# A change to a kernel

A Trainium2 kernel in raw Bass. Each change is traced through the code before it is run; then its result is given, and at the end why.

## The inputs

From the reference program:

~~~python
D_MODEL = 1024
BATCH = 1
SEQ = 256
DEPTH = 1
DEC_BATCH = 8
DEC_SEQ = 1
PAST_LEN = 2048
PAGE_SIZE = 128
LRU_WIDTH = D_MODEL
LRU_BLOCKS = 8
LRU_BLOCK = LRU_WIDTH // LRU_BLOCKS
CONV_WIDTH = 4
LRU_C = 8.0
RET_HEADS = 4
RET_DK = D_MODEL // RET_HEADS
RET_DV = 2 * RET_DK
RET_CHUNK = 128
ROPE_BASE = 10000.0
MEM_TOKENS = 256
MEM_HEADS = 4
MEM_DH = D_MODEL // MEM_HEADS
N_GROUPS = 4
EXP_PER_GROUP = 8
N_EXPERTS = N_GROUPS * EXP_PER_GROUP
EXP_FF = 512
TOP_K_IN_GROUP = 2
N_BRANCHES = 3
EPS = 1e-6
SPLITS = (LRU_WIDTH, LRU_WIDTH, RET_HEADS * RET_DK, RET_HEADS * RET_DK,
          RET_HEADS * RET_DV, RET_HEADS * RET_DV, MEM_HEADS * MEM_DH, N_BRANCHES * D_MODEL)
IN_WIDTH = sum(SPLITS)
kernel_name = 'hybrid_rglru_retention_memxattn_hmoe_step'
~~~

The reference program's inputs, by name, type and shape:

~~~text
x_prompt: float32 [1, 256, 1024]
x_sample: float32 [8, 1, 1024]
mem_prompt: float32 [1, 256, 1024]
state_conv: float32 [1, 8, 3, 1024]
state_lru: float32 [1, 8, 1024]
state_ret: float32 [1, 8, 4, 256, 512]
cache_mem_k: float32 [1, 8, 256, 4, 256]
cache_mem_v: float32 [1, 8, 256, 4, 256]
norm_mix: float32 [1, 1024]
norm_ffn: float32 [1, 1024]
norm_mem: float32 [1, 1024]
norm_final: float32 [1024]
w_in: float32 [1, 1024, 12288]
w_mem_kv: float32 [1, 1024, 2048]
conv_w: float32 [1, 4, 1024]
conv_b: float32 [1, 1024]
w_r: float32 [1, 8, 128, 128]
b_r: float32 [1, 1024]
w_i: float32 [1, 8, 128, 128]
b_i: float32 [1, 1024]
lru_lambda: float32 [1, 1024]
w_branch_lru: float32 [1, 1024, 1024]
w_branch_ret: float32 [1, 2048, 1024]
w_branch_mem: float32 [1, 1024, 1024]
w_out: float32 [1, 1024, 1024]
w_grp: float32 [1, 1024, 4]
b_grp: float32 [1, 4]
w_exp_router: float32 [1, 4, 1024, 8]
b_exp_router: float32 [1, 4, 8]
w_gate: float32 [1, 4, 8, 1024, 512]
w_up: float32 [1, 4, 8, 1024, 512]
w_down: float32 [1, 4, 8, 512, 1024]
~~~

## The kernel

This version passes the check below. Parts that the changes do not touch are left out, as marked.

~~~python
from contextlib import ExitStack
import numpy as np
import concourse.bass as bass
from concourse import mybir
F32 = mybir.dt.float32
BF16 = mybir.dt.bfloat16
I32 = mybir.dt.int32
ACT = mybir.ActivationFunctionType
ALU = mybir.AluOpType
AX = mybir.AxisListType
P = 128
D = 1024
KT = D // P
TP, NS = 256, 8
T = TP + NS
HEADS, DK, DV = 4, 256, 512
VT = HEADS * DV // P
# ... lines 18 to 24 left out
CHUNK = 2048
RING = 6
RING1 = 5
# ... lines 28 to 34 left out
def shape_constants():
    f = np.float32
    half = DK // 2
# ... lines 38 to 52 left out
    parts = {
        "cos": np.cos(ang), "sin": np.sin(ang), "dmask": mask.reshape(P, -1),
# ... lines 55 to 58 left out
    at, cols, off = {}, [], 0
    for name, a in parts.items():
        at[name] = (off, off + a.shape[1])
# ... lines 62 to 79 stand in the diff
    "sp4": (KT, "load", "q"),
    "brh": (2 * KT, "load", "q"),
    "stats": (64, "load", "v"),
# ... lines 83 to 92 stand in the diff
    "mqT": (KT * T, "mq", "uy"),
    "mqs_rows": (D, "mq", "k"),
    "mq_row0": (D, "mq", "k"),
# ... lines 96 to 136 stand in the diff
    "xr0": (TT * D // 2, "route", "end"),
    "xr1": (TT * D // 2, "route", "end"),
    "xr2": (TT * D // 2, "route", "end"),
    "xres": (512, "route", "end"),
    "lgt": (TT * NLOG, "route", "end"),
    "Rc": (TT * COLS, "route", "end"),
    "Wc": (TT * COLS, "route", "end"),
    "M01": (TT * EXPERTS, "route", "end"),
    "tmpA": (TT * OVER * EXPERTS, "route", "end"),
    "tmpB": (TT * 64, "route", "end"),
# ... lines 147 to 153 left out
    "XgT": (2 * KT * SLOTS, "route", "end"),
    "SwT": (2 * T, "route", "end"),
    "tg": (256, "route", "end"),
    "hid": (256, "route", "end"),
    "hT": (256, "route", "end"),
    "yS": (2 * D, "route", "end"),
    "acc": (KT * T, "route", "end"),
    "tmid": (256, "route", "end"),
    "zero_row": (D, "route", "end"),
    "hid_z": (8, "route", "end"),
# ... lines 164 to 184 stand in the diff
    for i, m in enumerate(main):
        out.append(m)
        while n * len(main) < (i + 1) * len(side):
            out.append(side[n])
            n += 1
    return out
def tensor_order():
    t = lambda kind, n: [(kind, i) for i in range(n)]
    heads = range(HEADS)
    lg = [[("lg", h, 0), ("lg", h, 1)] for h in heads]
# ... lines 195 to 217 stand in the diff
    def __init__(self, engine, default):
        self.engine, self.default, self.count, self.last = engine, default, {}, None
    def did(self, instruction, sem=None):
        sem = self.default if sem is None else sem
        if isinstance(sem, tuple):
            sem, count = sem
        else:
            count = self.count[id(sem)] = self.count.get(id(sem), 0) + 1
        instruction.then_inc(sem, 1)
        self.last = (sem, count)
    def settle(self):
        if self.last:
            self.engine.wait_ge(*self.last)
def build_program(nc, dram, outs, const_at):
    order = tensor_order()
    where, uses, turn = {}, [0] * 8, {"proj": 0, "side": 0}
    for task in order:
        kind = task[0]
        if kind in NO_PSUM:
            continue
        if kind in ("sc", "so"):
# ... lines 239 to 242 left out
        if kind in PROJECTIONS:
# ... lines 244 to 253 left out
    chunks, chunk_of, last_task = [], {}, []
    def chunk(kind, c, ap):
        chunk_of[(kind, c)] = len(chunks)
# ... lines 257 to 259 left out
    for task in order:
        kind = task[0]
        if kind not in PROJECTIONS or task[1] % 2:
            continue
        c = task[1] // 2
        if kind in ("mk", "mv"):
# ... lines 266 to 279 left out
    with ExitStack() as ctx:
        place_of = place_buffers()
        arena = ctx.enter_context(nc.sbuf_tensor("arena", [P, ARENA], F32))
        def buf(name):
            at = place_of[name]
            return arena[:, at:at + BUFFERS[name][0]]
        def tiles(ap, n):
            return ap.rearrange("p (k n) -> p k n", k=n)
        ring = arena[:, 0:2 * RING * CHUNK]
        slot = tiles(ring, 2 * RING)
        const = buf("const")
        def k_(name):
            a, b = const_at[name]
            home, first = {"cos": ("rope", 0), "sin": ("rope", 0), "dmask": ("dmask", NROPE)}.get(
                name, ("const", NROPE + NMASK))
            return buf(home)[:, a - first:b - first]
        ident = k_("ident")
        ones = buf("ones")
        chan = buf("chan")
# ... lines 299 to 304 stand in the diff
        sp4 = buf("sp4")
        brh = buf("brh")
# ... lines 307 to 310 left out
        wr = tiles(buf("wr"), KT)
        wi = tiles(buf("wi"), KT)
        sconv = buf("sconv").rearrange("p (k j b) -> p k j b", k=KT, j=3)
        slru = tiles(buf("slru"), KT)
        mk_rows = tiles(buf("mk_rows"), 2)
        mv_rows = tiles(buf("mv_rows"), 2)
        mkT = tiles(buf("mkT"), KT)
# ... lines 318 to 323 left out
        L = buf("L")
        prob = buf("prob").rearrange("p (a l m) -> p a l m", a=2, l=2)
        probT = tiles(buf("probT"), 2)
        cT = tiles(buf("cT"), KT)
        uxp = tiles(buf("uxp"), KT)
        uc = tiles(buf("uc"), KT)
        convt = buf("convt")
        Tr = tiles(buf("Tr"), KT)
        Ti = tiles(buf("Ti"), KT)
        Rb = tiles(buf("Rb"), KT)
        uyT = tiles(buf("uyT"), KT)
        lru_st = tiles(buf("lru_st"), KT)[:, :, 0:9]
        conv_st = tiles(buf("conv_st"), KT)[:, :, 0:11]
        qT = tiles(buf("qT"), KT)
        kT = tiles(buf("kT"), KT)
        rtmp = buf("rtmp")
        vT = tiles(buf("vT"), VT)
        v_rows = tiles(buf("v_rows"), 2)
        k_rows = tiles(buf("k_rows"), 2)
# ... lines 343 to 349 stand in the diff
        cs = buf("cs")
        QM = buf("QM").rearrange("p (k b c) -> p k b c", k=KT, b=NS)
        QMd = place_of["QM"]
        attT = buf("attT")
        oT = tiles(buf("oT"), VT)
        S_st = tiles(buf("S_st"), 2)
        os_ = buf("os")
        merged = tiles(buf("merged"), KT)
        tgate = tiles(buf("tgate"), KT)
        gt = tiles(buf("gt"), 2)
        sq2 = tiles(buf("sq2"), 4)
        sq3 = tiles(buf("sq3"), KT)
# ... lines 362 to 384 left out
        acc = tiles(buf("acc"), KT)
# ... lines 386 to 388 left out
        def diagonal(at, n):
            return arena[:, at:at + 64 * n].rearrange("p (k x) -> p k x", x=64)[:, :, 0:64:9]
        psum = ctx.enter_context(nc.psum_tensor("psum", [P, 8, 512], F32))
        sem = lambda name: ctx.enter_context(nc.semaphore(name))
# ... lines 393 to 398 stand in the diff
        ones_set = sem("ones_set")
        squares = sem("squares")
# ... lines 401 to 407 left out
        probs_spread, bank7_zero = sem("probs_spread"), sem("bank7_zero")
        cache_neg_max, pads_zero = sem("cache_neg_max"), sem("pads_zero")
        x3_ready, eq_built, swish_mid = sem("x3_ready"), sem("eq_built"), sem("swish_mid")
        lam_abs, lam_exp, rates = sem("lam_abs"), sem("lam_exp"), sem("rates")
        conv_done, gate_act, lru_roots_in, lru_roots = sem("conv_done"), sem("gate_act"), sem("lru_roots_in"), sem("lru_roots")
# ... lines 413 to 420 stand in the diff
        o_normed, g_tanh, ret_ready = sem("o_normed"), sem("g_tanh"), sem("ret_ready")
        branch_merged = sem("branch_merged")
        stored = sem("stored")
        lru_staged, conv_staged = sem("lru_staged"), sem("conv_staged")
# ... lines 425 to 434 left out
        scatter_full, scatter_added = sem("scatter_full"), sem("scatter_added")
        tiles03_used, down01_used = sem("tiles03_used"), sem("down01_used")
# ... lines 437 to 442 stand in the diff
        def read(eng, task):
            b, n = where[task]
            eng.wait_ge(psum_free[b], n + 1)
        def ps(task):
            return psum[:, where[task][0], :]
        def free_of(task):
            b, n = where[task]
            return psum_free[b], n + 1
        XSQ = {"mem_sq": 1, "x_sq": 2}
        last = {k: (k, n - 1) for k, n in (("mk", 8), ("mv", 8), ("mq", 8), ("ux", 8), ("uy", 8), ("q", 8), ("k", 8),
# ... lines 453 to 480 left out
        def gather(pe, g, half, built=1):
# ... lines 482 to 512 left out
        def expert_loaded(pe, e, s, half, lag):
            first = 0 if s >= RING else 16 * ring_uses[s]
            if lag == 2:
                pe.wait_ge(chunk_loaded[s], 8 * e + (first + 16 - 8 * half))
# ... lines 517 to 547 left out
        def _(sp):
            sp.dma_start(const, dram["const"][:, NROPE + NMASK:]).then_inc(const_in, 16)
            sp.dma_start(chan, dram["chan"]).then_inc(const_in, 16)
            for h in range(2):
                sp.dma_start(memT[:, 4 * h:4 * h + 4], dram["memT"].rearrange("(k p) n -> p k n", p=P)[:, 4 * h:4 * h + 4]).then_inc(mem_in, 16)
            sp.dma_start(slot[:, 0, :].rearrange("p (k n) -> p k n", k=KT), chunks[0]).then_inc(chunk_loaded[0], 16)
            sp.dma_start(xT[:], dram["xT"].rearrange("(k p) n -> p k n", p=P)).then_inc(x_in, 16)
            for n in range(1, NCH):
                if n == 4:
                    sp.dma_start(wr, dram["w_r"].rearrange("n c d -> c n d")).then_inc(gate_in, 16)
                    sp.dma_start(wi, dram["w_i"].rearrange("n c d -> c n d")).then_inc(gate_in, 16)
                    sp.dma_start(sconv, dram["sconv"].rearrange("p (k j b) -> p k j b", k=KT, j=3)).then_inc(gate_in, 16)
                    sp.dma_start(slru, dram["slru"].rearrange("p (k b) -> p k b", k=KT)).then_inc(gate_in, 16)
                    sp.dma_start(rout, dram["router"].rearrange("(k p) n -> p k n", p=P)).then_inc(gate_in, 16)
# ... lines 562 to 567 stand in the diff
                    chunk_loaded[n % RING1], 16)
            wg = dram["w_gate"].rearrange("g e (k p) f -> (g e) p k f", p=P)
            wu = dram["w_up"].rearrange("g e (k p) f -> (g e) p k f", p=P)
            wd = dram["w_down"].rearrange("g e (k p) d -> (g e) p k d", p=P)
            def expert_part(e, i):
                w = (wg, wu, wg, wu, wd, wd)[i]
                if i < 4:
                    lo = 4 * (i // 2)
                    return w[bass.ds(e, 1), :, lo:lo + 4, :].rearrange("a p k f -> p (a k) f")
                lo = 2 * (i - 4)
                return w[bass.ds(e, 1), :, lo:lo + 2, :].rearrange("a p k f -> p (a k) f")
# ... lines 579 to 587 stand in the diff
                if i < RING1:
                    full(sp, last_task[max(n for n in range(NCH) if n % RING1 == i)])
                sp.dma_start(into(i, i), expert_part(1, i)).then_inc(chunk_loaded[i], 16)
            part_used = (tiles03_used, tiles03_used, gate_up_full, gate_up_full, down01_used, y_full)
            with sp.Fori(1, EXPERTS // 2) as pair:
                for j in range(2):
                    e = sp.snap(pair * 2 + j)
                    base = RING if j == 0 else 0
                    for i in range(6):
                        sp.wait_ge(part_used[i], e - 1)
                        sp.dma_start(into(base + i, i), expert_part(e, i)).then_inc(chunk_loaded[base + i], 16)
            sp.wait_ge(routed, 1)
            n_over = sp.value_load(ints[0:1, 0:1], min_val=0, max_val=OVER)
            with sp.If(n_over > 0):
                with sp.Fori(0, n_over) as j:
                    e = sp.value_load(ints[0:1, bass.ds(j + 8, 1)], min_val=0, max_val=EXPERTS - 1)
                    for i in range(6):
                        sp.wait_ge(part_used[i], j + EXPERTS)
                        sp.dma_start(into(RING + i, i), expert_part(e, i)).then_inc(chunk_loaded[RING + i], 16)
# ... lines 607 to 609 left out
            for q in range(4):
                sp.wait_ge(final_normed, 2 * q + 2)
                sp.dma_start(outs["y"].rearrange("(k p) n -> p k n", p=P)[:, 2 * q:2 * q + 2],
                             acc[:, 2 * q:2 * q + 2]).then_inc(stored, 16)
            sp.wait_ge(stored, 16 * 4)
            sp.nop()
        @block.gpsimd
        def _(pool):
            n_stored = 0
            sc_src = dram["state_conv"][:, 1:3, :]
            pool.dma_start(outs["conv_keep"], sc_src).then_inc(pool_out, 16)
            n_stored += 1
            def load_kv(n):
                b = n % NS
                src = dram["cache_mem_k" if n < NS else "cache_mem_v"][b].rearrange("(m p) h d -> p m (h d)", p=P)
                pool.dma_start(kv[:, n % 2, :].rearrange("p (m d) -> p m d", m=2), src).then_inc(kv_in[n % 2], 16)
# ... lines 626 to 634 left out
            pool.dma_start(outs["mem_k"].rearrange("(m p) d -> p m d", p=P), mk_rows).then_inc(pool_out, 16)
            read(pool, last["mv"])
            pool.dma_start(outs["mem_v"].rearrange("(m p) d -> p m d", p=P), mv_rows).then_inc(pool_out, 16)
# ... lines 638 to 649 left out
            for b in range(2, NS):
                pool.wait_ge(v_used, b - 1)
                load_kv(NS + b)
# ... lines 653 to 668 stand in the diff
                    pool.wait_ge(v_bcast, s)
                pool.dma_start(v_row0[0:1, :], vs_rows[b:b + 1, hp * D:(hp + 1) * D]).then_inc(v_row_in, 16)
# ... lines 671 to 673 left out
                nc.gpsimd.partition_broadcast(vb[:, s % 2, :], v_row0[0:1, :], P).then_inc(v_bcast, 1)
            read(pool, ("vs", 3))
            read(pool, ("scT",))
# ... lines 677 to 694 stand in the diff
        def _(pe):
            def begin(task):
                b, n = where[task]
                if n >= 1:
                    pe.wait_ge(psum_free[b], n)
            def end(task, mm):
                mm.then_inc(psum_full[where[task][0]], 1)
            def loaded(n):
                pe.wait_ge(chunk_loaded[n % RING1], 16 * (n // RING1 + 1))
# ... lines 704 to 732 left out
            for task in order:
# ... lines 734 to 736 left out
                if kind == "mem_sq":
                    pe.wait_ge(squares, 1)
                    column_sums(task, sq, KT, TP)
                elif kind == "x_sq":
                    pe.wait_ge(squares, 2)
# ... lines 742 to 755 left out
                elif kind in rhs_of:
# ... lines 757 to 760 left out
                    if task == ("ret_out", 0):
                        pe.wait_ge(ret_ready, VT)
# ... lines 763 to 829 left out
                elif kind == "spT":
                    pe.wait_ge(prob_normed, 2 * HEADS + 1)
# ... lines 832 to 836 left out
                elif kind == "sc":
                    b = task[1]
                    if b == 0:
                        read(pe, ("spT",))
                        pe.wait_ge(bank7_zero, 1)
# ... lines 842 to 888 left out
                elif kind == "S":
# ... lines 890 to 893 left out
                    for m in range(2):
                        mm = pe.matmul(ps(task)[:, 0:DV], k_rows[:, m, (2 * h + i) * P:(2 * h + i + 1) * P],
                                       v_rows[:, m, h * DV:(h + 1) * DV], start=m == 0, stop=m == 1)
                    end(task, mm)
                elif kind == "so":
                    s = task[1]
                    b, hp = n_state(s)
                    if s == 0:
                        pe.wait_ge(bank7_zero, 2)
                    pe.wait_ge(st_updated, s + 1)
                    for i in range(2):
# ... lines 905 to 911 stand in the diff
                    read(pe, ("so", 0))
                    begin(task)
                    for j in range(4):
                        mm = pe.transpose(ps(task)[:, j * P:(j + 1) * P], os_[:, j * P:(j + 1) * P], ident)
                    end(task, mm)
                elif kind == "on":
                    pe.wait_ge(squares, 3 + task[1])
                    column_sums(task, sq2, 4, T)
                elif kind == "x2_sq":
                    pe.wait_ge(squares, 3 + HEADS)
# ... lines 922 to 945 left out
            pe.wait_ge(squares, 4 + HEADS)
# ... lines 947 to 950 left out
        def _(act):
            steps = Steps(act, act_step)
            def run(out, in_, func, sem=None, **kw):
                steps.did(nc.scalar.activation(out, in_, func, **kw), sem)
# ... lines 955 to 960 left out
            for task in order:
# ... lines 962 to 972 left out
                elif kind in ("mk", "mv"):
                    i = task[1]
                    full(act, task)
                    dst = mk_rows if kind == "mk" else mv_rows
                    run(dst[:, i % 2, (i // 2) * 256:(i // 2 + 1) * 256], ps(task)[:, 0:256], ACT.Copy, free_of(task))
                elif kind in ("mq", "uy", "q", "v", "ux"):
                    i = task[1]
                    full(act, task)
                    if task == ("ux", 0):
                        act.wait_ge(pads_zero, 1)
                        act.wait_ge(pool_out, 16 * 3)
                    dst = {"mq": mqT, "uy": uyT, "q": qT, "v": vT, "ux": uxp}[kind]
                    lo = 3 if kind == "ux" else 0
# ... lines 986 to 1009 left out
                elif kind == "pv":
                    _, h, j = task
                    full(act, task)
                    run(cT[:, 2 * h + j, 0:TP], ps(task)[:, 0:TP], ACT.Copy, free_of(task))
                elif kind in ("r", "i"):
                    n = task[1]
                    full(act, task)
                    act.wait_ge(rates, 1)
                    dst = (Tr if kind == "r" else Ti)[:, n, :]
                    col = n if kind == "r" else KT + n
                    run(dst, ps(task)[:, 0:T], ACT.Tanh, free_of(task), scale=0.5, bias=brh[:, col:col + 1])
# ... lines 1021 to 1031 stand in the diff
                    _, m, q = task
                    full(act, task)
                    for h2 in range(2):
                        h = 2 * q + h2
                        c = HEADS * m + h
                        run(k_rows[:, m, 256 * h:256 * h + 256], ps(task)[:, 256 * h2:256 * h2 + 256], ACT.Copy,
                            free_of(task) if h2 else None, scale=k_("kdec")[:, c:c + 1])
                elif kind == "sl":
                    act.wait_ge(cache_neg_max, 1)
                    run(p32[0:32, :], ps(task)[0:32, 0:TP], ACT.Exp, free_of(task), scale=DK ** -0.5,
                        bias=stats[0:32, 16:17], accum_out=stats[0:32, 17:18])
                elif kind == "sc" and task[1] == NS - 1:
                    act.wait_ge(v_used, NS)
                    run(cs, psum[:, 7, 0:TP], ACT.Copy, psum_free[7])
                elif kind == "vs":
                    full(act, task)
                    q = task[1]
                    run(vs_rows[0:NS, 512 * q:512 * q + 512], ps(task)[0:NS, :], ACT.Copy, free_of(task))
                elif kind == "vr":
                    _, m, q = task
                    full(act, task)
                    run(v_rows[:, m, 512 * q:512 * q + 512], ps(task), ACT.Copy, free_of(task))
# ... lines 1054 to 1068 stand in the diff
                        run(os_, psum[:, 7, :], ACT.Copy, psum_free[7])
                elif kind == "o":
                    _, h, j = task
                    full(act, task)
                    run(oT[:, 4 * h + j, 0:TP], ps(task)[:, 0:TP], ACT.Copy, free_of(task))
                elif kind == "S":
                    _, h, i = task
                    n = 2 * h + i
                    full(act, task)
                    if n >= 2:
                        act.wait_ge(s_out[n % 2], 16 * (n // 2))
                    run(S_st[:, n % 2, :], ps(task), ACT.Copy, free_of(task))
                    steps.settle()
                    act.dma_start(outs["ret_p"][h, i * P:(i + 1) * P, :], S_st[:, n % 2, :]).then_inc(s_out[n % 2], 16)
                elif kind == "on":
                    h = task[1]
                    if h == 0:
                        read(act, ("soT",))
                    if h >= 1:
                        full(act, ("on", h - 1))
                    run(sq2, oT[:, 4 * h:4 * h + 4, :], ACT.Square, squares)
                    full(act, task)
                    if h >= 2:
                        act.wait_ge(o_normed, h - 1)
                    run(rstd[:, h % 2, :], ps(task)[:, 0:T], ACT.Sqrt, free_of(task), scale=4.0 / DV, bias=eps_col[:, 2:3])
                elif kind == "g":
                    i = task[1]
                    full(act, task)
                    if i >= 2:
                        act.wait_ge(ret_ready, i - 1)
# ... lines 1099 to 1105 stand in the diff
                return min(P, T - t * P), t, slice(512 * k4, 512 * k4 + 512)
            act.wait_ge(x_split, 1)
            for u in range(2 * TT):
                n, t, c = rows_of(u)
                act.wait_ge(row_full, u + 1)
                run(xr[0][0:n, t, c], psum[0:n, u % 2, :], ACT.Copy, row_high)
                act.wait_ge(row_rest, u + 1)
                run(xr[1][0:n, t, c], xres[0:n, :], ACT.Copy, row_mid)
# ... lines 1114 to 1152 left out
            act.wait_ge(x3_ready, 1)
# ... lines 1154 to 1157 left out
        def _(dve):
            V = nc.vector
            steps = Steps(dve, dve_step)
            did, settle = steps.did, steps.settle
            def v(instruction, sem=None):
                did(instruction, sem)
                settle()
# ... lines 1165 to 1171 left out
            for task in order:
# ... lines 1173 to 1179 left out
                elif kind == "lam":
                    lam, y, s_, s2, c_, t_ = (small[:, 8 * i:8 * i + 8] for i in (7, 0, 1, 2, 3, 4))
                    v(V.tensor_scalar(lam, cvs("lam"), -1.0, None, ALU.mult))
                    v(V.tensor_tensor(y, lam, cvs("lam"), ALU.max), lam_abs)
# ... lines 1184 to 1203 left out
                elif kind == "lg":
                    _, h, l = task
                    full(dve, task)
# ... lines 1207 to 1209 left out
                    if l == 1:
                        for l in range(2):
                            read(dve, ("lg", h, l))
                            c = stats[:, 8 + 2 * h + l:9 + 2 * h + l]
                            v(V.reciprocal(c, c))
# ... lines 1215 to 1221 stand in the diff
                        for k in range(KT):
                            src, dst = uxp[:, k, j:j + TP], uc[:, k, 0:TP]
                            if j == 3:
                                did(V.tensor_scalar(dst, src, cv("w3", k), cv("conv_b", k), ALU.mult, ALU.add))
                            else:
                                did(V.scalar_tensor_tensor(dst, src, cv(f"w{j}", k), dst, ALU.mult, ALU.add))
                        settle()
                    us, ut = uc[:, :, TP:T], tiles(convt, KT)
                    shape = (P, KT, NS)
                    v(V.tensor_tensor(us, uxp[:, :, 3 + TP:3 + T], bc(cvs("w3").unsqueeze(2), shape), ALU.mult))
# ... lines 1232 to 1244 left out
                elif kind == "lru":
# ... lines 1246 to 1252 left out
                    v(V.memset(Tr[:, :, 0:1], 0.5))
                    v(V.tensor_tensor(Ti, Tr, Ti, ALU.mult))
                    for k in range(KT):
                        did(V.tensor_tensor_scan(Tr[:, k, 0:TP], Rb[:, k, 0:TP], Ti[:, k, 0:TP], 0.0, ALU.mult, ALU.add))
                    v(V.tensor_tensor(Tr[:, :, TP:T], Rb[:, :, TP:T], slru, ALU.mult))
                    v(V.tensor_tensor(Tr[:, :, TP:T], Tr[:, :, TP:T], Ti[:, :, TP:T], ALU.add))
                    v(V.tensor_copy(lru_st, Tr[:, :, TP - 1:T]), lru_staged)
                elif kind == "gelu":
                    read(dve, last["uy"])
# ... lines 1262 to 1269 stand in the diff
                elif kind in ("rot_q", "rot_k"):
                    x = (qT if kind == "rot_q" else kT).rearrange("p (h i) t -> p h i t", i=2)
                    x1, x2_ = x[:, :, 0, :], x[:, :, 1, :]
# ... lines 1273 to 1278 stand in the diff
                    v(V.tensor_tensor(x2_, x2_, cos, ALU.mult))
                    v(V.tensor_tensor(x1, x1, t1, ALU.subtract))
                    v(V.tensor_tensor(x2_, x2_, t2, ALU.add), q_rotated if kind == "rot_q" else k_rotated)
                    if kind == "rot_q":
# ... lines 1283 to 1288 stand in the diff
                    v(V.tensor_scalar(c, c, DK ** -0.5, None, ALU.mult), cache_neg_max)
                    read(dve, task)
                    v(V.reciprocal(stats[0:32, 17:18], stats[0:32, 17:18]))
                    v(V.tensor_scalar(p32[0:32, :], p32[0:32, :], stats[0:32, 17:18], None, ALU.mult), prob_normed)
                elif kind == "spT":
                    full(dve, task)
                    for m in range(2):
                        v(V.tensor_copy(diagonal(PMd + 256 * m, HEADS),
                                        ps(task)[:, 32 * m:32 * m + 32].rearrange("p (b h) -> p h b", h=HEADS)),
                          free_of(task) if m else None)
                elif kind == "scT":
                    full(dve, task)
                    for j in range(2):
                        v(V.tensor_copy(cT.rearrange("p (h j) t -> p h j t", j=2)[:, :, j, TP:T],
                                        ps(task)[:, j * P:(j + 1) * P].rearrange("p (h b) -> p h b", h=HEADS)[:, :, 0:NS]),
                          free_of(task) if j else None)
                    v(V.memset(psum[:, 7, :], 0.0), bank7_zero)
                elif kind == "att":
                    h = task[1]
                    full(dve, task)
                    if h >= 1:
                        full(dve, ("o", h - 1, 3))
                    v(V.tensor_tensor(attT, ps(task)[:, 0:384], k_("dmask")[:, 384 * h:384 * h + 384], ALU.mult),
                      free_of(task))
                elif kind == "so":
                    s = task[1]
                    b, hp = n_state(s)
                    dve.wait_ge(v_bcast, s + 1)
# ... lines 1317 to 1323 stand in the diff
                elif kind == "soT":
                    full(dve, task)
                    for h in range(HEADS):
                        did(V.tensor_copy(oT[:, 4 * h:4 * h + 4, TP:T],
                                          ps(task).rearrange("p (j c) -> p j c", j=4)[:, :, 32 * h:32 * h + NS]),
                            free_of(task) if h == HEADS - 1 else None)
                elif kind == "on":
# ... lines 1331 to 1348 left out
                elif kind in ("ret_out", "mem_out"):
                    i = task[1]
                    full(dve, task)
                    read(dve, ("gb" if kind == "ret_out" else "gc", i))
                    x = tgate[:, i, :]
                    v(V.scalar_tensor_tensor(x, x, 1.0, ps(task)[:, 0:T], ALU.add, ALU.mult), free_of(task))
                    v(V.tensor_tensor(merged[:, i, :], merged[:, i, :], x, ALU.add), branch_merged)
# ... lines 1356 to 1374 stand in the diff
            v(V.memset(lgt, 0.0))
            v(V.memset(hid_z, 0.0), x_split)
            for u in range(2 * TT):
# ... lines 1378 to 1380 left out
                v(V.tensor_tensor(xres[0:n, :], psum[0:n, u % 2, :], xr[0][0:n, t, c], ALU.subtract), row_rest)
# ... lines 1382 to 1407 left out
            for g in range(G):
                src = lgt[:, :, G + g * E8:G + (g + 1) * E8]
# ... lines 1410 to 1471 left out
            def build(g, col, half):
# ... lines 1473 to 1479 left out
                V.tensor_copy(Sb[:, half, :, :], eq[:, :, 0:SLOTS]).then_inc(dve_step, 1)
                V.tensor_tensor(Sw[:, half, :, :], eq, bc(Wc[:, :, col], sh3), ALU.mult).then_inc(onehot_built, 1)
            def hidden(e):
                dve.wait_ge(gate_tanh, e + 1)
                V.scalar_tensor_tensor(tmid, tg, 1.0, psum[:, 2, 0:256], ALU.add, ALU.mult).then_inc(swish_mid, 1)
                dve.wait_ge(swish_mid, e + 1)
                V.tensor_tensor(hid, tmid, psum[:, 2, 256:512], ALU.mult).then_inc(hid_ready, 1)
            def add_scattered(n):
                for d in range(KT):
                    dve.wait_ge(scatter_full, n * KT + (d + 1))
                    V.tensor_tensor(acc[:, d, :], acc[:, d, :], psum[:, 6 + d % 2, 0:T], ALU.add).then_inc(
# ... lines 1491 to 1507 left out
                    hidden(j + EXPERTS)
                    add_scattered(j + (EXPERTS + 1))
# ... lines 1510 to 1516 stand in the diff
            for k in range(KT):
                V.scalar_tensor_tensor(acc[:, k, :], acc[:, k, :], cv("norm_final", k), rstd[:, 0, :],
                                       ALU.mult, ALU.mult).then_inc(final_normed, 1)
_OUTS = {
    "y": (D, T), "conv_keep": (NS, 2, D), "conv_new": (P, KT, 11), "lru": (P, KT, 9),
    "ret_p": (HEADS, DK, DV), "ret_s": (NS, HEADS, DK, DV), "mem_k": (TP, D), "mem_v": (TP, D),
}
def kernel(**inputs):
# ... lines 1525 to 1549 left out
    dram = {n: nc.dram_tensor(f"in_{n}", a.shape, F32, kind="ExternalInput").ap() for n, a in arrays.items()}
    outs = {n: nc.dram_tensor(f"out_{n}", s, F32, kind="ExternalOutput").ap() for n, s in _OUTS.items()}
# ... lines 1552 to 1555 left out
    rows = lambda a: a.transpose(2, 1, 0).reshape(a.shape[2], D)
    conv, lru = rows(o["conv_new"]), rows(o["lru"])
# ... lines 1558 to 1561 left out
~~~

## The check

Each version is built for the chip and then run in the instruction-level simulator with its race detector on. The run must end, and the outputs must be finite and agree with the reference within bounds. A version can fail by a data race, a semaphore race, a deadlock, NaN or inf, wrong values, a read of memory that it has not written, or a refusal by the build. The simulator fills memory that was never written with NaN and refuses most reads of bytes that still belong to an earlier tile.

## Change 1, to the kernel above

~~~diff
--- before.py
+++ after.py
@@ -62,18 +62,19 @@
         off += a.shape[1]
         cols.append(a.astype(f))
     return np.ascontiguousarray(np.concatenate(cols, axis=1)), at
-STAGES = ["load", "mem", "mq", "ux", "uy", "q", "k", "v", "rows", "ga", "g", "ret", "gc", "mem_out", "x2", "route",
-          "moe", "end"]
+STAGES = ["load", "mem", "mq", "ux", "uy", "q", "k", "v", "rows", "ga", "gc", "gb", "g", "ret", "x2", "route", "moe",
+          "end"]
 ARENA = 53192
 NCONST = shape_constants()[0].shape[1]
 NROPE, NMASK = 2 * T, HEADS * 384
 BUFFERS = {
     "rope": (NROPE, "load", "v"),
-    "dmask": (NMASK, "load", "ga"),
+    "dmask": (NMASK, "load", "gc"),
     "const": (NCONST - NROPE - NMASK, "load", "end"),
     "ones": (P, "load", "end"),
     "chan": (12 * KT, "load", "end"),
-    "xT": (KT * T, "load", "end"),
+    "xT": (KT * T, "load", "mem"),
+    "x": (KT * T, "gb", "end"),
     "xnT": (KT * T, "load", "route"),
     "rstd": (2 * T, "load", "end"),
     "small": (KT * 8, "load", "q"),
@@ -83,10 +84,10 @@
     "eps_col": (8, "load", "end"),
     "memT": (KT * TP, "load", "mem"),
     "sq": (KT * T, "load", "mem"),
-    "wr": (KT * P, "load", "k"),
-    "wi": (KT * P, "load", "k"),
-    "sconv": (KT * 3 * NS, "load", "q"),
-    "slru": (KT * NS, "load", "k"),
+    "wr": (KT * P, "load", "q"),
+    "wi": (KT * P, "load", "q"),
+    "sconv": (KT * 3 * NS, "load", "uy"),
+    "slru": (KT * NS, "load", "v"),
     "mk_rows": (2 * D, "mem", "mq"),
     "mv_rows": (2 * D, "mem", "uy"),
     "mkT": (KT * TP, "mem", "uy"),
@@ -96,41 +97,41 @@
     "qb": (2 * D, "mq", "k"),
     "kv": (2 * 2 * D, "mq", "v"),
     "prod": (2 * D, "mq", "k"),
-    "L": (64, "mq", "v"),
+    "L": (64, "mq", "k"),
     "prob": (4 * TP, "ux", "uy"),
     "probT": (2 * TP, "ux", "uy"),
-    "cT": (KT * T, "ux", "mem_out"),
-    "uxp": (KT * 272, "ux", "q"),
-    "uc": (KT * T, "q", "k"),
-    "convt": (64, "q", "q"),
-    "Tr": (KT * T, "q", "v"),
-    "Ti": (KT * T, "q", "v"),
+    "cT": (KT * T, "ux", "gc"),
+    "uxp": (KT * 272, "ux", "uy"),
+    "uc": (KT * T, "uy", "v"),
+    "convt": (64, "uy", "uy"),
+    "Tr": (KT * T, "q", "rows"),
+    "Ti": (KT * T, "q", "rows"),
     "Rb": (KT * T, "q", "v"),
     "uyT": (KT * T, "uy", "ga"),
     "lru_st": (KT * 16, "ux", "end"),
     "conv_st": (KT * 16, "ux", "end"),
-    "qT": (KT * T, "q", "ga"),
-    "kT": (KT * T, "k", "ga"),
-    "rtmp": (HEADS * 2 * T, "v", "v"),
+    "qT": (KT * T, "q", "gc"),
+    "kT": (KT * T, "k", "gc"),
+    "rtmp": (HEADS * 2 * T, "k", "v"),
     "vT": (VT * T, "v", "rows"),
-    "v_rows": (2 * HEADS * DV, "rows", "ga"),
-    "k_rows": (2 * D, "v", "ga"),
-    "vs_rows": (HEADS * DV, "rows", "ga"),
-    "v_row0": (D, "rows", "ga"),
-    "vb": (2 * D, "rows", "ga"),
-    "st": (2 * 4 * DV, "rows", "ga"),
-    "p32": (TP, "v", "v"),
-    "PM": (512, "v", "v"),
-    "cs": (TP, "v", "rows"),
-    "QM": (KT * 64, "v", "ga"),
-    "attT": (384, "ga", "ga"),
+    "v_rows": (2 * HEADS * DV, "rows", "gc"),
+    "k_rows": (2 * D, "v", "gc"),
+    "vs_rows": (HEADS * DV, "rows", "gc"),
+    "v_row0": (D, "rows", "gc"),
+    "vb": (2 * D, "rows", "gc"),
+    "st": (3 * 4 * DV, "rows", "gc"),
+    "p32": (TP, "k", "k"),
+    "PM": (512, "k", "v"),
+    "cs": (TP, "k", "rows"),
+    "QM": (KT * 64, "k", "gc"),
+    "attT": (384, "ga", "gc"),
     "oT": (VT * T, "ga", "ret"),
-    "S_st": (2 * DV, "ga", "g"),
-    "os": (DV, "ga", "g"),
+    "S_st": (2 * DV, "ga", "gb"),
+    "os": (DV, "ga", "gb"),
     "merged": (KT * T, "ga", "x2"),
-    "tgate": (KT * T, "g", "x2"),
-    "gt": (2 * T, "g", "x2"),
-    "sq2": (4 * T, "g", "g"),
+    "tgate": (KT * T, "gc", "x2"),
+    "gt": (2 * T, "g", "g"),
+    "sq2": (4 * T, "gb", "gb"),
     "sq3": (KT * T, "route", "end"),
     "rout": (KT * NLOG, "load", "end"),
     "rbias": (NLOG, "load", "end"),
@@ -164,21 +165,24 @@
 }
 def place_buffers():
     stage = {s: i for i, s in enumerate(STAGES)}
-    held = [(0, RING1 * CHUNK, 0, stage["end"]), (RING1 * CHUNK, 2 * RING * CHUNK, stage["ret"], stage["end"])]
-    found = {}
-    for name, (size, first, last) in sorted(
-            BUFFERS.items(), key=lambda x: -x[1][0] * (stage[x[1][2]] - stage[x[1][1]] + 1) ** 2):
-        a, b, at = stage[first], stage[last], 0
-        size = (size + 7) // 8 * 8
-        for lo, hi, x, y in sorted(held):
-            if b < x or y < a or hi <= at:
-                continue
-            if lo >= at + size:
-                break
-            at = hi
-        assert at + size <= ARENA, (name, at, size)
-        held.append((at, at + size, a, b))
-        found[name] = at
+    def place(power):
+        held = [(0, RING1 * CHUNK, 0, stage["end"]), (RING1 * CHUNK, 2 * RING * CHUNK, stage["ret"], stage["end"])]
+        found = {}
+        for name, (size, first, last) in sorted(
+                BUFFERS.items(), key=lambda x: -x[1][0] * (stage[x[1][2]] - stage[x[1][1]] + 1) ** power):
+            a, b, at = stage[first], stage[last], 0
+            size = (size + 7) // 8 * 8
+            for lo, hi, x, y in sorted(held):
+                if b < x or y < a or hi <= at:
+                    continue
+                if lo >= at + size:
+                    break
+                at = hi
+            held.append((at, at + size, a, b))
+            found[name] = at
+        return found, max(h[1] for h in held)
+    found, top = min((place(n / 20) for n in range(61)), key=lambda x: x[1])
+    assert top <= ARENA, top
     return found
 def weave(main, side):
     out, n = [], 0
@@ -195,23 +199,26 @@
     pv = [[("pT", h), ("pv", h, 0), ("pv", h, 1)] for h in heads]
     attn = lg[0] + lg[1] + pv[0] + lg[2] + pv[1] + lg[3] + pv[2] + pv[3]
     gates = [x for n in range(KT) for x in (("r", n), ("i", n))]
-    cache = [("sl",), ("spT",)] + t("sc", NS) + [("scT",)]
+    kl = t("kl", NS)
+    cache = [("sl",), ("spT",)] + t("sc", NS)
     krows = [("kr", m, q) for m in range(2) for q in range(2)]
+    v = t("v", VT)
     vrows = t("vs", 4) + [("vr", m, q) for q in range(4) for m in range(2)]
     ret = []
     for h in heads:
         ret += [("att", h)] + [("o", h, j) for j in range(4)] + [("S", h, i) for i in range(2)]
     so = t("so", 2 * NS)
+    branches = t("ga", 8) + t("lru_out", 8) + t("gc", 8) + t("mem_out", 8)
     return (
-        [("mem_sq",), ("lam",), ("x_sq",)] + t("mk", 8) + weave(t("mv", 8), t("mkT", 4)) + t("mq", 8) + t("mqs", 2)
-        + weave(t("ux", 8) + t("uy", 8), attn)[:]
-        + [("conv",)] + weave(t("q", 8) + t("k", 8), weave(gates, t("kl", NS)) + [("lru",)])
-        + [("rot_q",), ("rot_k",)] + weave(t("v", 16), [("gelu",)] + krows + cache)
-        + vrows + weave(t("ga", 8) + t("lru_out", 8), weave(ret, so) + [("soT",)])
-        + t("on", 4) + t("g", 16) + t("gb", 8) + t("ret_out", 8) + t("gc", 8) + t("mem_out", 8)
-        + t("x2", 8) + [("x2_sq",)]
+        [("mem_sq",)] + t("mk", 8)[:4] + [("x_sq",), ("lam",)] + t("mk", 8)[4:] + weave(t("mv", 8), t("mkT", 4))
+        + t("mq", 8) + t("mqs", 2) + weave(t("ux", 8), weave(attn[:11], kl[:2])) + [("conv",)]
+        + weave(t("uy", 8), weave(attn[11:], kl[2:5])) + weave(t("q", 8), weave(gates, kl[5:])) + [("rot_q",)]
+        + weave(t("k", 8), cache[:5]) + [("rot_k",), ("lru",)] + weave(v[:6], cache[5:]) + [("lru_root",), ("gelu",)]
+        + weave(v[6:12], krows) + [("gelu_tanh",)] + v[12:] + [("scT",)]
+        + vrows + weave(weave(branches, ret), so) + weave(t("gb", 8), [("soT",)] + t("on", 4)) + t("g", 16)
+        + t("ret_out", 8) + t("x2", 8) + [("x2_sq",)]
     )
-NO_PSUM = {"lam", "conv", "kl", "lru", "gelu", "rot_q", "rot_k"}
+NO_PSUM = {"lam", "conv", "kl", "lru", "lru_root", "gelu", "gelu_tanh", "rot_q", "rot_k"}
 PROJECTIONS = {"mk", "mv", "mq", "ux", "uy", "q", "k", "v", "g", "ga", "gb", "gc", "lru_out", "ret_out",
                "mem_out", "x2"}
 class Steps:
@@ -299,6 +306,7 @@
         cv = lambda name, kt: chan[:, CH[name] * KT + kt:CH[name] * KT + kt + 1]
         cvs = lambda name: chan[:, CH[name] * KT:(CH[name] + 1) * KT]
         xT = tiles(buf("xT"), KT)
+        x_res = tiles(buf("x"), KT)
         xnT = tiles(buf("xnT"), KT)
         rstd = tiles(buf("rstd"), 2)
         small = buf("small")
@@ -343,7 +351,7 @@
         vs_rows = buf("vs_rows")
         v_row0 = buf("v_row0")
         vb = tiles(buf("vb"), 2)
-        st = buf("st").rearrange("p (s i v) -> p s i v", s=2, i=4)
+        st = buf("st").rearrange("p (s i v) -> p s i v", s=3, i=4)
         p32 = buf("p32")
         PM = buf("PM").rearrange("p (m h b c) -> p m h b c", m=2, h=HEADS, b=NS)
         PMd = place_of["PM"]
@@ -393,6 +401,7 @@
         psum_full = [sem(f"psum_full_{b}") for b in range(8)]
         psum_free = [sem(f"psum_free_{b}") for b in range(8)]
         chunk_loaded = [sem(f"chunk_loaded_{s}") for s in range(2 * RING)]
+        x_again = sem("x_again")
         mem_in, x_in, const_in, gate_in = sem("mem_in"), sem("x_in"), sem("const_in"), sem("gate_in")
         act_step, dve_step = sem("act_step"), sem("dve_step")
         pool_step = sem("pool_step")
@@ -413,8 +422,8 @@
         gelu_in, gelu_tanh, lru_ready = sem("gelu_in"), sem("gelu_tanh"), sem("lru_ready")
         q_rotated, k_rotated = sem("q_rotated"), sem("k_rotated")
         v_row_in, v_bcast = sem("v_row_in"), sem("v_bcast")
-        st_in = [sem("st_in_0"), sem("st_in_1")]
-        st_out = [sem("st_out_0"), sem("st_out_1")]
+        st_in = [sem(f"st_in_{i}") for i in range(3)]
+        st_out = [sem(f"st_out_{i}") for i in range(3)]
         st_decayed, st_updated, st_read = sem("st_decayed"), sem("st_updated"), sem("st_read")
         att_masked = sem("att_masked")
         s_out = [sem("s_out_0"), sem("s_out_1")]
@@ -437,6 +446,11 @@
         pool_out = sem("pool_out")
         final_normed, final_sum, final_root = sem("final_normed"), sem("final_sum"), sem("final_root")
         row_full, logits_full, masks_ready, ranks_full = sem("row_full"), sem("logits_full"), sem("masks_ready"), sem("ranks_full")
+        def states_stored(eng):
+            for i in range(3):
+                eng.wait_ge(st_out[i], 16 * len(range(i, 2 * NS, 3)))
+            for i in range(2):
+                eng.wait_ge(s_out[i], 16 * HEADS)
         def full(eng, task):
             b, n = where[task]
             eng.wait_ge(psum_full[b], n + 1)
@@ -562,6 +576,9 @@
                     sp.dma_start(rbias[0:1, :NLOG], dram["rbias"]).then_inc(gate_in, 16)
                     sp.dma_start(buf("rope"), dram["const"][:, 0:NROPE]).then_inc(gate_in, 16)
                     sp.dma_start(buf("dmask"), dram["const"][:, NROPE:NROPE + NMASK]).then_inc(gate_in, 16)
+                if n == chunk_of[("g", 0)]:
+                    states_stored(sp)
+                    sp.dma_start(x_res[:], dram["xT"].rearrange("(k p) n -> p k n", p=P)).then_inc(x_again, 16)
                 if n >= RING1:
                     full(sp, last_task[n - RING1])
                 sp.dma_start(slot[:, n % RING1, :].rearrange("p (k n) -> p k n", k=KT), chunks[n]).then_inc(
@@ -579,9 +596,7 @@
             def into(s, i):
                 return slot[:, s, :].rearrange("p (k n) -> p k n", k=4 if i < 4 else 2)
             sp.wait_ge(ret_ready, VT)
-            for half in range(2):
-                sp.wait_ge(st_out[half], 16 * NS)
-                sp.wait_ge(s_out[half], 16 * HEADS)
+            states_stored(sp)
             for i in range(6):
                 sp.dma_start(into(RING + i, i), expert_part(0, i)).then_inc(chunk_loaded[RING + i], 16)
             for i in range(6):
@@ -653,16 +668,17 @@
                 if b == 3:
                     pool.wait_ge(conv_staged, 1)
                     pool.dma_start(outs["conv_new"], conv_st).then_inc(pool_out, 16)
-                    pool.wait_ge(lru_staged, 1)
-                    pool.dma_start(outs["lru"], lru_st).then_inc(pool_out, 16)
-                    n_stored += 2
+                    n_stored += 1
+            pool.wait_ge(lru_staged, 1)
+            pool.dma_start(outs["lru"], lru_st).then_inc(pool_out, 16)
+            n_stored += 1
             def load_state(s):
                 b, hp = n_state(s)
                 src = dram["state_ret"][b, 2 * hp:2 * hp + 2].rearrange("h (i p) v -> p (h i) v", p=P)
-                if s >= 2:
-                    pool.wait_ge(st_out[s % 2], 16 * (s // 2))
-                    pool.wait_ge(st_read, s - 1)
-                pool.dma_start(st[:, s % 2], src).then_inc(st_in[s % 2], 16)
+                if s >= 3:
+                    pool.wait_ge(st_out[s % 3], 16 * (s // 3))
+                    pool.wait_ge(st_read, s - 2)
+                pool.dma_start(st[:, s % 3], src).then_inc(st_in[s % 3], 16)
             def v_broadcast(s):
                 b, hp = n_state(s)
                 if s >= 1:
@@ -677,18 +693,19 @@
             pool.wait_ge(lru_ready, 1)
             load_state(0)
             load_state(1)
+            load_state(2)
             v_broadcast(0)
             v_broadcast(1)
             for s in range(2 * NS):
                 b, hp = n_state(s)
                 pool.wait_ge(st_updated, s + 1)
                 dst = outs["ret_s"][b, 2 * hp:2 * hp + 2].rearrange("h (i p) v -> p (h i) v", p=P)
-                pool.dma_start(dst, st[:, s % 2]).then_inc(st_out[s % 2], 16)
+                pool.dma_start(dst, st[:, s % 3]).then_inc(st_out[s % 3], 16)
                 if s + 2 < 2 * NS:
-                    load_state(s + 2)
                     v_broadcast(s + 2)
-            pool.wait_ge(st_out[0], 16 * NS)
-            pool.wait_ge(st_out[1], 16 * NS)
+                    if s >= 1:
+                        load_state(s + 2)
+            states_stored(pool)
             pool.wait_ge(pool_out, 16 * n_stored)
             nc.gpsimd.nop()
         @block.tensor
@@ -905,7 +922,7 @@
                         for h2 in range(2):
                             h = 2 * hp + h2
                             mm = pe.matmul(psum[32 * h:32 * h + NS, 7, :], QM[:, 2 * h + i, b, :],
-                                           st[:, s % 2, 2 * h2 + i, :],
+                                           st[:, s % 3, 2 * h2 + i, :],
                                            start=b == 0 and i == 0, stop=b == NS - 1 and i == 1)
                     mm.then_inc(st_read, 1)
                 elif kind == "soT":
@@ -1021,11 +1038,11 @@
                     if kind == "r":
                         steps.settle()
                         run(dst, dst, ACT.Tanh, scale=sp4[:, n:n + 1], bias=sp4[:, n:n + 1])
-                elif kind == "lru":
+                elif kind == "lru_root":
                     act.wait_ge(lru_roots_in, 1)
                     run(Rb, Rb, ACT.Sqrt, lru_roots, scale=2.0, bias=eps_col[:, 1:2])
                     run(Tr, Tr, ACT.Sqrt, lru_roots)
-                elif kind == "gelu":
+                elif kind == "gelu_tanh":
                     act.wait_ge(gelu_in, 1)
                     run(Ti, Ti, ACT.Tanh, gelu_tanh, scale=float(np.sqrt(2.0 / np.pi)))
                 elif kind == "kr":
@@ -1054,15 +1071,15 @@
                 elif kind in ("ga", "gb", "gc"):
                     i = task[1]
                     full(act, task)
-                    if kind == "gc":
+                    if kind == "gb":
                         act.wait_ge(branch_merged, i + 1)
                     run((merged if kind == "ga" else tgate)[:, i, :], ps(task)[:, 0:T], ACT.Tanh, free_of(task), scale=0.5)
                 elif kind == "so":
                     s = task[1]
                     b, hp = n_state(s)
-                    act.wait_ge(st_in[s % 2], 16 * (s // 2 + 1))
+                    act.wait_ge(st_in[s % 3], 16 * (s // 3 + 1))
                     for h2 in range(2):
-                        v = st[:, s % 2, 2 * h2:2 * h2 + 2, :]
+                        v = st[:, s % 3, 2 * h2:2 * h2 + 2, :]
                         run(v, v, ACT.Copy, st_decayed, scale=GAMMA[2 * hp + h2])
                     if s == 2 * NS - 1:
                         act.wait_ge(st_read, 2 * NS)
@@ -1099,7 +1116,7 @@
                     run(gt[:, i % 2, :], ps(task)[:, 0:T], ACT.Tanh, g_tanh, scale=0.5)
                 elif kind == "x2_sq":
                     read(act, ("x2", KT - 1))
-                    run(sq3, xT, ACT.Square, squares)
+                    run(sq3, x_res, ACT.Square, squares)
                     norm_root(task, T, 0, D)
             def rows_of(u):
                 t, k4 = divmod(u, 2)
@@ -1215,7 +1232,6 @@
                             v(V.tensor_scalar(prob[:, h % 2, l, :], prob[:, h % 2, l, :], c, None, ALU.mult), prob_normed)
                 elif kind == "conv":
                     read(dve, last["ux"])
-                    full(dve, ("pv", HEADS - 1, 1))
                     dve.wait_ge(gate_in, 16 * 8)
                     did(V.tensor_copy(conv_st, uxp[:, :, TP:TP + 11]), conv_staged)
                     for j in (3, 2, 1, 0):
@@ -1262,8 +1278,6 @@
                     v(V.tensor_tensor(Ti, uyT, uyT, ALU.mult))
                     v(V.tensor_scalar(Ti, Ti, 0.044715, 1.0, ALU.mult, ALU.add))
                     v(V.tensor_tensor(Ti, Ti, uyT, ALU.mult), gelu_in)
-                    v(V.memset(PM, 0.0))
-                    v(V.memset(psum[:, 7, :], 0.0), bank7_zero)
                     dve.wait_ge(gelu_tanh, 1)
                     v(V.scalar_tensor_tensor(uyT, Ti, 1.0, uyT, ALU.add, ALU.mult))
                     v(V.scalar_tensor_tensor(uyT, uyT, 0.5, Tr, ALU.mult, ALU.mult), lru_ready)
@@ -1273,6 +1287,7 @@
                     t1, t2 = (rtmp[:, i * HEADS * T:(i + 1) * HEADS * T].rearrange("p (h t) -> p h t", h=HEADS) for i in (0, 1))
                     cos, sin = (bc(k_(n).unsqueeze(1), (P, HEADS, T)) for n in ("cos", "sin"))
                     read(dve, last["q" if kind == "rot_q" else "k"])
+                    full(dve, ("i", KT - 1))
                     v(V.tensor_tensor(t1, x2_, sin, ALU.mult))
                     v(V.tensor_tensor(t2, x1, sin, ALU.mult))
                     v(V.tensor_tensor(x1, x1, cos, ALU.mult))
@@ -1283,6 +1298,8 @@
                         v(V.memset(QM, 0.0))
                         v(V.tensor_copy(diagonal(QMd, KT), qT[:, :, TP:T]))
                 elif kind == "sl":
+                    v(V.memset(buf("PM"), 0.0))
+                    v(V.memset(psum[:, 7, :], 0.0), bank7_zero)
                     full(dve, task)
                     c = stats[0:32, 16:17]
                     v(V.tensor_reduce(c, ps(task)[0:32, 0:TP], AX.X, ALU.max, negate=True))
@@ -1317,7 +1334,7 @@
                     dve.wait_ge(st_decayed, 2 * s + 2)
                     for h2 in range(2):
                         for i in range(2):
-                            x = st[:, s % 2, 2 * h2 + i, :]
+                            x = st[:, s % 3, 2 * h2 + i, :]
                             did(V.scalar_tensor_tensor(x, vb[:, s % 2, h2 * DV:(h2 + 1) * DV],
                                                        kT[:, 2 * (2 * hp + h2) + i, TP + b:TP + b + 1], x,
                                                        ALU.mult, ALU.add), st_updated if h2 and i else None)
@@ -1356,19 +1373,18 @@
                 elif kind == "x2":
                     i = task[1]
                     full(dve, task)
-                    did(V.scalar_tensor_tensor(xT[:, i, :], ps(task)[:, 0:T], 0.5, xT[:, i, :], ALU.mult, ALU.add),
+                    dve.wait_ge(x_again, 16)
+                    did(V.scalar_tensor_tensor(x_res[:, i, :], ps(task)[:, 0:T], 0.5, x_res[:, i, :], ALU.mult, ALU.add),
                         free_of(task))
                 elif kind == "x2_sq":
                     settle()
                     read(dve, task)
                     v(V.reciprocal(rstd[:, 0, :], rstd[:, 0, :]))
                     for k in range(KT):
-                        did(V.scalar_tensor_tensor(xnT[:, k, :], xT[:, k, :], cv("norm_ffn", k), rstd[:, 0, :],
+                        did(V.scalar_tensor_tensor(xnT[:, k, :], x_res[:, k, :], cv("norm_ffn", k), rstd[:, 0, :],
                                                    ALU.mult, ALU.mult), x2_normed if k == KT - 1 else None)
             settle()
-            for half in range(2):
-                dve.wait_ge(st_out[half], 16 * NS)
-                dve.wait_ge(s_out[half], 16 * HEADS)
+            states_stored(dve)
             for x in xr:
                 did(V.memset(x[:, 2, :], 0.0))
             v(V.memset(zero_row, 0.0))
@@ -1510,7 +1526,7 @@
             with dve.Else():
                 dve.nop()
             dve.nop()
-            V.tensor_tensor(acc, acc, xT, ALU.add).then_inc(x3_ready, 1)
+            V.tensor_tensor(acc, acc, x_res, ALU.add).then_inc(x3_ready, 1)
             dve.wait_ge(final_root, 1)
             V.reciprocal(rstd[:, 0, :], rstd[:, 0, :]).then_inc(final_root, 1)
             dve.wait_ge(final_root, 2)
~~~

### Trace

1. Diff, in order.
   - STAGES drops `mem_out` and runs `ga, gc, gb, g, ret, x2`.
   - BUFFERS: `xT` ends at `mem`; new `x` spans `gb`..`end`; `wr`/`wi` end at `q`; `uc` starts at `uy`; `Tr`/`Ti` end at `rows`; `rtmp`, `p32`, `PM`, `cs`, `QM` start at `k`; `st` has three slots.
   - `place_buffers` tries 61 powers and asserts the best top.
   - `tensor_order` is rewoven; `lru_root` and `gelu_tanh` split off.
   - `x_again`, three `st_in`/`st_out` and `states_stored` are new.
   - SP reloads x before chunk `("g",0)`.
   - The pool's `lru_staged` wait leaves its V loop.
   - ACT root and tanh move; `gb`, not `gc`, waits `branch_merged`.
   - DVE `conv` loses `full(("pv",3,1))`; the rotations gain `full(("i",7))`; PM and bank 7 zeroing move to `sl`.
   - x2 and the tail use `x_res`.

2. State ring. `range(i, 16, 3)` has 6, 5, 5 members, matching the stores at s%3. At s=0 there is no load; at s=1 `load_state(3)` waits `st_out[0]` ≥ 16 and `st_read` ≥ 1, so store 0 and matmul 0 are over. At s=8, load 10 waits `st_out[1]` ≥ 48 (stores 1, 4, 7) and `st_read` ≥ 8. At s=13, load 15 waits `st_out[0]` ≥ 80 (stores 0..12) and `st_read` ≥ 13. ACT waits `16*(s//3+1)`, which is 96 for s=15. One load per semaphore is in flight, so the Trainium skill's DMA page warning on shared semaphores does not bite. The counts agree.

3. Does splitting the root hang? DVE `lru` precedes `v[:6]`, while `lru_root` on ACT comes after `sc` 7. ACT there waits `v_used` ≥ 8, set by the cache-V work. `sc` 0 needs `read(pe, ("spT",))` and `bank7_zero`, both made by DVE before `lru`. The pool's V loads need `conv_staged`, made earlier, and no longer `lru_staged`; the old position would have closed a cycle. ACT then reaches `lru_root`; `gelu_tanh` waits `gelu_in`, which DVE gives after `lru`. No cycle shows. The start of DVE's `lru` branch is left out.

4. `conv` without the `pv` wait: `uc` starts at `uy`, and no buffer ends at `ux`. Those ending at `mq` or `mem` include `mk_rows`, whose store ACT awaited with `pool_out` ≥ 48 before `ux` 0. `mqT`, `prob`, `probT`, `mv_rows` live through `uy`, where `attn[11:]` runs. The removed wait guarded an overlap that can no longer arise.
   Next, `qT` over `uxp`: q0 is not made to wait for `conv`, but `pT` 3 precedes it on PE and needs head 3's `prob_normed`, which DVE gives after `conv`. Ordered.

5. `k`-stage buffers written by DVE in `rot_q`: `rtmp` and `QM` may cover `wr`/`wi`. `full(dve, ("i", KT - 1))` ends those matmul reads.
   What of `brh` and `sp4`, also ending at `q`? They are ACT operands for r7 and i7. Weaving 8 q tasks with 19 side items puts items 17 and 18, r7 and i7, after q7. So `read(dve, last["q"])` does not cover ACT's last gate reads, and `full` covers only PE. If the 24 words lie under `rtmp` or `QM`, this is a race. They are tiny and placed near last, at the lowest hole free over stages 0 to 5; some sizes are left out, so the address cannot be formed. Open, conditional on placement.

6. `Tr`/`Ti` to `rows`: `st`, `vs_rows`, `vb` start at `rows` and cannot cover them. `Rb` ends at `v`, but ACT passes `gelu_tanh` before `vs` 0, so DVE's scan has ended. The pool waits `lru_ready` before loading `st`. `tgate` (from `gc`) over `uyT` (to `ga`): gc0 follows lru_out 7 on PE, and ACT waits `full`.

7. `tgate` reuse: gb i waits `branch_merged` ≥ i+1, incremented by mem_out i on DVE. `ret_out` reads `("gb", i)`. This mirrors the former pair with branches exchanged. The `lru_out` branch on DVE is left out.

8. The x reload. SP issues it after `states_stored`, before that iteration's `full(last_task[n - RING1])`. Chunk g0 follows 4 `gb` chunks, so the preceding iteration awaited g0−6, mem_out 4 and 5. Must st and QM reads be over?
   The outer weave has 60 mains and 16 `so`. `so` 15 follows main 56; main 58 is `S` (3,1); main 59 is mem_out 7. ACT at `so` 15 waits `st_read` ≥ 16, then copies and stores `S` (3,1), whose `s_out` SP awaits. So st, QM, vb, `k_rows` and `v_rows` are finished.

9. mem_out 7 comes after `S` (3,1), and it reads `cT`. `cT` ends at `gc` and `x` starts at `gb`, so the stages would let them overlap, and nothing printed orders the DMA after that matmul. Do they overlap?
   `x` lives through `ret`, and `held` reserves words 10240..24576 from `ret` to `end`, so x sits at 24576 or above. `cT` is released before `ret` and takes the lowest gap from 10240.
   - At power 2: `dmask` (1536·121) and `kv` (4096·36) go ahead of `cT` (2112·64), giving about 15872..17984.
   - At power 0: `st` takes 10240..16384, `vT` 16384..20608, `oT` starts at 24576, and `v_rows` (4096) cannot fit in 20608..24576, which leaves room for `cT`.

   At both powers `cT` stays below 24576, disjoint from x. The address split closes it for the powers tried.

10. SP hang at g0? `states_stored` needs work only through mem_out's chunks, all issued earlier; the `gb` chunks are issued too. No cycle.

11. x users: DVE waits `x_again` ≥ 16 before x2. ACT's Square comes after `read(("x2", 7))`, so it follows DVE. `xnT` and the final add read `x_res`. No read of dead `xT` remains in the printed lines. Early reuse of `xT` by `mqT` is ordered through `xnT`. For `kv`, the pool's first waits are left out.

12. `sl`: the PM memset and bank 7 memset settle before `full(sl)`; `sc` 0 waits `bank7_zero` ≥ 1. scT gives 2 and `so` 0 waits 2. `PM` is copied by `spT` later on DVE. `prob_normed` 9 is 8 attention rows plus this one. `gate_in` ≥ 128 matches 8 DMAs.

13. Expert loads reuse 10240..24576 after `ret_ready` 16 and `states_stored`; `gt`, now ending at `g`, has had its last DVE read by then.

14. Weighing: no certain fault was found. The riskiest new access is the x reload beside mem_out 7, kept apart by the `held` line reserving 10240..24576 from `ret`. The residual is a conditional race of `rtmp`/`QM` over `brh`/`sp4`, plus unseen pool waits for `kv`. The forecast is a pass, with a data race as the main alternative.

Verdict before the run: it passes the check (chance of passing: 68 in 100).

### Result

The version failed with a data race.

~~~text
RaceCondition: Single-core race (core 0)
WRITE(arena) without proper synchronization with prior op READ(arena) that updates st_out_0 to 96, but this WRITE only waited on st_out_0 >= 80. The prior op is SDMA packets on SWDGE queue 0 (qPoolDynamic) engines 0,1,2,3,4,5,6,7,8,9,10,11,12,13,14,15 (#76 on engine 0).
Prior Instruction I-597 :  PL DMACopy wait:S[st_updated]>=16 out=[dt.float32@out_ret_s_set+3932160:[[512, 128], [65536, 4], [1, 512]]] in=[dt.float32@arena_set+10240:[[53192, 128], [512, 4], [1, 512]]] queue=qPoolDynamic mode=Copy oob_is_err=True cce_op=AluOpType.bypass single_packet=False ant_dge_precooked=False  update:S[st_out_0]+=16
Current Instruction I-3904 : ACT Activation wait:S[psum_free_5]>=31 out=[dt.float32@arena_set+10240:[[53192, 128], [1, 1056]]] in=[dt.float32@arena_set+26688:[[53192, 128], [1, 1056]], 0, 1, 0] func=ActivationFunctionType.Square  update:S[squares]++1
~~~

## Trying a fix

I-597 is the pool's store of state 15: `st[:, s % 3]` is slot 0 at word 10240, and it raises `st_out_0` to 96. I-3904 is ACT's `run(sq2, ...)` for `("on", 0)`, 4*264 = 1056 words at 10240. ACT's `read(act, ("soT",))` covers matmuls and DVE, not that store. The 80 comes from `load_state(15)`, through `st_in[0]`. The change sets it off: `sq2` now starts at `gb`, right after the longer `st` ends at `gc`, and `place_buffers` lays it there. ACT needs the stores' completion before the first Square; `states_stored(act)` gives it without moving buffers, and also covers a later `gt` over `S_st`. The same slip is possible at the x reload: `x` may cover `cT`, which `("mem_out", 7)` reads, so SP should wait for that matmul.

~~~diff
--- before.py
+++ after.py
@@ -578,4 +578,5 @@
                     sp.dma_start(buf("dmask"), dram["const"][:, NROPE:NROPE + NMASK]).then_inc(gate_in, 16)
                 if n == chunk_of[("g", 0)]:
+                    full(sp, ("mem_out", 7))
                     states_stored(sp)
                     sp.dma_start(x_res[:], dram["xT"].rearrange("(k p) n -> p k n", p=P)).then_inc(x_again, 16)
@@ -1102,4 +1103,5 @@
                     if h == 0:
                         read(act, ("soT",))
+                        states_stored(act)
                     if h >= 1:
                         full(act, ("on", h - 1))
~~~

ACT now awaits 96, 80 and 80 on `st_out` and 64 on each `s_out` before `sq2`. All those stores are issued by the pool after `st_updated` or by ACT itself earlier, so no cycle arises. SP's wait needs only chunks issued before `g` 0. Placement and counts are unchanged. The remaining risk is another reuse later in the program that this first race hid, such as at the route stage; a pass is the likelier result. Chance of passing: 79 in 100.

The patched version passed the check.

The run confirms that the race is gone with both hunks in place; the patched version was not run on a chip. `states_stored(act)` cures the fault and gives up overlap of the first Square with the last state stores. The message names only `st_out_0`, whose wait for 96 is the one that this race needs; the other counts in `states_stored(act)` go beyond it. SP's `full(sp, ("mem_out", 7))` was not tested alone. `read(dve, ("i", KT - 1))` would also close step 5's `brh`/`sp4` question, which the patch leaves open.

## Why change 1 failed

The deciding rule is that a stage number orders nothing at run time: reuse must be ordered after the DMA that still reads the bytes, as by a wait for its full completion count. No store wait was printed here before the change, and `sq2` then began at `g`, also the stage right after the end of `st` at `ga`; likely placement protected these lines.

On a chip, harm is possible: the overview page calls unsynchronised concurrent access a real hazard, and the stored `ret_s` state could take squares (not run).

The trace in hindsight. No step visited the Square into `sq2`. Step 8 showed SP waiting for every store and went on to "So st, QM, vb, `k_rows` and `v_rows` are finished", which holds for SP's reload only; ACT had merely `st_read` ≥ 16. Only `x` and `sq2` start at `gb`, and only `x` was followed. Since `x` lives past `ret`, it must sit at 24576 or higher, while `sq2` ends before `ret` and can take a gap from 10240, where step 9 itself put `st` at power 0.

Step 9 also closed on two sample powers, and the message shows that the layout built is neither of the two that it worked out. `oT` is at 26688, not 24576. `st` is at 10240, so `dmask`, alive at the same stages, cannot be there. The `x` against `cT` question was therefore not closed; the patched version orders the pair with a wait that no run shows to be needed.

Step 5's conditional race rests on lines that the patch leaves alone, and the patched version passed.

To carry over. When buffer lifetimes are shortened in a stage-based arena, list each buffer that begins in any later stage and can take the released words, and check that its first writer is ordered after any DMA still reading or writing the released buffer, as by a wait, its own or passed on through a chain of semaphores, for that DMA's full completion count; another engine's wait that no semaphore passes on, or a matmul's read count, does not cover it.
